# A change to a kernel

A Trainium2 kernel in Tile for eight cores. Each change is traced through the code before it is run; then its result is given, and at the end why.

## The inputs

From the reference program:

~~~python
D_MODEL = 2048
BATCH = 1
SEQ = 256
DEPTH = 2
CHUNK = 64
N_META = 16
N_A_LAYERS = DEPTH // 2
N_B_LAYERS = DEPTH - N_A_LAYERS
SSD_EXPAND = 2
SSD_D_INNER = SSD_EXPAND * D_MODEL
SSD_HEADDIM = 64
SSD_HEADS = SSD_D_INNER // SSD_HEADDIM
SSD_GROUPS = 8
SSD_HEADS_PER_GROUP = SSD_HEADS // SSD_GROUPS
SSD_STATE = 128
SSD_CONV = 4
SSD_CONV_DIM = SSD_D_INNER + 2 * SSD_GROUPS * SSD_STATE
SSD_IN_DIM = SSD_D_INNER + SSD_CONV_DIM + SSD_HEADS
SB_HEAD_DIM = 128
SB_HEADS = D_MODEL // SB_HEAD_DIM
SB_WIDTH = SB_HEADS * SB_HEAD_DIM
Q_BLOCK = 128
FFN_HIDDEN = -(-8 * D_MODEL // (3 * 256)) * 256
EPS = 1e-6
kernel_name = "yoco_ssd_stickbreaking_hybrid"
_drawn_inputs = setup_float32
def setup_float32(seed: int = 0) -> dict:
    key = jax.random.key(0)
    ks = jax.random.split(key, 24)
    f32 = jnp.float32
    def nrm(k, shape, scale):
        return jax.random.normal(k, shape, f32) * scale
    x = nrm(ks[0], (BATCH, SEQ, D_MODEL), 1.0)
    meta_tokens = nrm(ks[1], (N_META, D_MODEL), 1.0)
    norm_mix = 1.0 + nrm(ks[2], (DEPTH, D_MODEL), 0.02)
    norm_ffn = 1.0 + nrm(ks[3], (DEPTH, D_MODEL), 0.02)
    ssd_in_proj = nrm(ks[4], (N_A_LAYERS, D_MODEL, SSD_IN_DIM), D_MODEL ** -0.5)
    ssd_conv_w = nrm(ks[5], (N_A_LAYERS, SSD_CONV, SSD_CONV_DIM), SSD_CONV ** -0.5)
    ssd_conv_b = nrm(ks[6], (N_A_LAYERS, SSD_CONV_DIM), 0.02)
    dt0 = jnp.exp(jax.random.uniform(ks[7], (N_A_LAYERS, SSD_HEADS), f32,
                                     math.log(1e-3), math.log(1e-1)))
    ssd_dt_bias = dt0 + jnp.log(-jnp.expm1(-dt0))
    ssd_a_log = jnp.log(jax.random.uniform(ks[8], (N_A_LAYERS, SSD_HEADS), f32, 1.0, 16.0))
    ssd_d = 1.0 + nrm(ks[9], (N_A_LAYERS, SSD_HEADS), 0.02)
    ssd_norm = 1.0 + nrm(ks[10], (N_A_LAYERS, SSD_D_INNER), 0.02)
    ssd_out_proj = nrm(ks[11], (N_A_LAYERS, SSD_D_INNER, D_MODEL), SSD_D_INNER ** -0.5)
    kv_norm = 1.0 + nrm(ks[12], (D_MODEL,), 0.02)
    w_kv = nrm(ks[13], (D_MODEL, 2 * SB_WIDTH), D_MODEL ** -0.5)
    sb_w_q = nrm(ks[14], (N_B_LAYERS, D_MODEL, SB_WIDTH), D_MODEL ** -0.5)
    sb_w_o = nrm(ks[15], (N_B_LAYERS, SB_WIDTH, D_MODEL), SB_WIDTH ** -0.5)
    ffn_gate_up = nrm(ks[16], (DEPTH, D_MODEL, 2 * FFN_HIDDEN), D_MODEL ** -0.5)
    ffn_down = nrm(ks[17], (DEPTH, FFN_HIDDEN, D_MODEL), FFN_HIDDEN ** -0.5)
    final_norm = 1.0 + nrm(ks[18], (D_MODEL,), 0.02)
    return {"x": x, "meta_tokens": meta_tokens, "norm_mix": norm_mix, "norm_ffn": norm_ffn,
            "ssd_in_proj": ssd_in_proj, "ssd_conv_w": ssd_conv_w, "ssd_conv_b": ssd_conv_b,
            "ssd_dt_bias": ssd_dt_bias, "ssd_a_log": ssd_a_log, "ssd_d": ssd_d,
            "ssd_norm": ssd_norm, "ssd_out_proj": ssd_out_proj, "kv_norm": kv_norm,
            "w_kv": w_kv, "sb_w_q": sb_w_q, "sb_w_o": sb_w_o, "ffn_gate_up": ffn_gate_up,
            "ffn_down": ffn_down, "final_norm": final_norm}
def setup_float32(seed=0):
    import zlib
    import numpy as np
    out = dict(_drawn_inputs(seed))
    spreads = {}
    factors = {'norm_ffn': 3.654,
     'ssd_d': 4.469,
     'ssd_norm': 3.376,
     'kv_norm': 19.421,
     'final_norm': 8.083}
    for name, (base, spread) in spreads.items():
        noise = np.random.default_rng([zlib.crc32(name.encode()), seed]).standard_normal(out[name].shape)
        drawn = base * np.exp(spread * noise) if base else spread * noise
        out[name] = __import__('jax').numpy.asarray(drawn.astype(out[name].dtype))
    for name, factor in factors.items():
        out[name] = (out[name] * factor).astype(out[name].dtype)
    return out
def setup_inputs():
    return {k: jnp.asarray(v).astype(jnp.bfloat16) for k, v in setup_float32(0).items()}
~~~

## The kernel

This version passes the check below. Parts that the changes do not touch are left out, as marked.

~~~python
from contextlib import ExitStack
import ml_dtypes
import numpy as np
import concourse.bass as bass
from concourse import mybir
BF = mybir.dt.bfloat16
FH = mybir.dt.float16
F32 = mybir.dt.float32
AF = mybir.ActivationFunctionType
ALU = mybir.AluOpType
AX = ("core_a", "core_b", "hbm")
GROUPS = [list(range(8))]
EPS = 1e-6
L = 272
HALVES = ((0, 144), (144, 128))
CHUNKS = ((0, 16), (16, 128), (144, 128))
def input_shard_spec():
    return {
        "norm_ffn": (None, AX),
                "final_norm": (AX,),
        "ssd_norm": (None, AX),
        "ssd_d": (None, AX),
        "ssd_dt_bias": (None, AX),
        "ssd_a_log": (None, AX),
        "ssd_out_proj": (None, None, AX),
        "sb_w_q": (None, None, AX),
        "sb_w_o": (None, None, AX),
        "ffn_down": (None, None, AX),
    }
def const_table():
    i = np.arange(128)
    r, c = i[:, None], i[None, :]
    mats = [
        (r == c),
        (r <= c),
        (r > c),
        -(r >= c).astype(np.float32),
        (r < c),
        np.where(r >= c, -1e30, 0.0),
        np.full((128, 128), 1.0 / 2048.0),
        np.full((128, 128), -1.0),
        np.full((128, 128), 1.0),
    ]
    return np.concatenate([np.asarray(m, np.float32) for m in mats], axis=1).astype(
        ml_dtypes.bfloat16
    )
def kernel(tc, ins, outs):
    nc = tc.nc
    with ExitStack() as es:
        es.enter_context(tc.manual_schedule(engines={getattr(mybir.EngineType, e) for e in ("PE", "SP", "Activation", "DVE", "Pool")}))
        _body(tc, nc, ins, outs[0], es)
def _body(tc, nc, ins, out, es):
    V, S, P, T, SP = nc.vector, nc.scalar, nc.gpsimd, nc.tensor, nc.sync
    wp = es.enter_context(tc.sbuf_pool(name="wp", bufs=1))
    cp = es.enter_context(tc.sbuf_pool(name="cp", bufs=1))
    ap_ = es.enter_context(tc.sbuf_pool(name="act", bufs=1))
    pm = es.enter_context(tc.psum_pool(name="pm", bufs=4))
    pq = es.enter_context(tc.psum_pool(name="pq", bufs=4))
    early = ExitStack()
    tp = early.enter_context(tc.sbuf_pool(name="early", bufs=1))
    front = ExitStack()
    fp = front.enter_context(tc.sbuf_pool(name="front", bufs=1, side="right"))
    def acc():
        return pm.tile([128, 512], F32, name="ps_mm", tag="mm")
    def sm():
        return pq.tile([128, 512], F32, name="ps_sm", tag="sm")
    epst = cp.tile([128, 1], F32, name="epst")
    V.memset(epst[:], EPS)
    def ln_set():
        S.preload_act_table_set("natural_log_exp_and_others")
    def tanh_set():
        S.preload_act_table_set("exp_and_others")
    def rsqrt(dst, src, scale=1.0):
        S.activation(dst, src, AF.Ln, bias=epst[0 : dst.shape[0], :], scale=scale)
        S.activation(dst, dst, AF.Exp, scale=-0.5)
    def dep(later, earlier):
        tc.add_manual_dep(
            later.ins, earlier.ins.name,
            mybir.DependencyInfo(mybir.DependencyClass.Sync, mybir.DependencyReason.DATA),
            reason="weight pacing",
        )
    hist = []
    def wload(dst, src, pace=3):
        d = SP.dma_start(out=dst, in_=src)
        if pace and len(hist) >= pace:
            dep(d, hist[-pace])
        hist.append(d)
    blk = {}
    def open_block(outs, n):
        close_block()
        st = ExitStack()
        cc = st.enter_context(tc.collective(replica_groups=GROUPS, shared_outs=outs, sems=n))
        blk.update(st=st, cc=cc, k=0)
    def close_block():
        if blk.get("st"):
            blk["st"].close()
            blk["st"] = None
    def send(items):
        cc, k0 = blk["cc"], blk["k"]
        blk["k"] += len(items)
        incs = []
        for k, (d, s_, dims) in enumerate(items):
            f, r = dims.split(" ", 1)
            pat = f"R {dims} -> S {f} R {r}" if f != "1" else f"R p {r} -> S (R p) {r}"
            incs.append(cc.remote_dma_broadcast_einops(d, s_, remote_sem=cc.sems[k0 + k], repeat=pat))
        for k, (d, _, _) in enumerate(items):
            cc.wait_inc(cc.sems[k0 + k], incs[k], acquire=[d])
    xin = wp.tile([128, 3, 2048], BF, name="xin", tag="wgu1")
    xm, xt = xin[0:16, 2, :], xin[:, 0:2, :]
    SP.dma_start(out=xt[:, 0, :], in_=ins["x"][0, 0:128, :])
    SP.dma_start(out=xt[:, 1, :], in_=ins["x"][0, 128:256, :])
    SP.dma_start(out=xm, in_=ins["meta_tokens"][:, :])
    pid = SP.partition_id()
    gpid = P.partition_id()
    warm = fp.tile([128, 512], BF, name="warm", tag="pre")
    V.memset(warm[:], 0.0)
    pw = sm()
    for _ in range(14):
        T.matmul(pw[:], warm[:, 0:128], warm[:], start=True, stop=True)
    ln_set()
    ctab = nc.inline_tensor(const_table(), name="consts")
    ctv = ctab[:, :].rearrange("p (a f) -> p a f", f=128)
    cst = cp.tile([128, 9, 128], BF, name="cst")
    S.dma_start(out=cst[:, 0, :], in_=ctv[:, 0, :])
    IDN, TRI, U, NL, SU, NEG, MEAN, NONE, ONES = (cst[:, i, :] for i in range(9))
    stk = cp.tile([24, 128], BF, name="stk")
    stm = cp.tile([16, 128], BF, name="stm")
    stl = cp.tile([80, 128], BF, name="stl")
    def rows(ap):
        return ap.rearrange("(a p) -> a p", p=128)
    cw, cb = ins["ssd_conv_w"], ins["ssd_conv_b"]
    S.dma_start(out=stm[:], in_=rows(ins["norm_mix"][0, :]))
    for k in range(4):
        P.dma_start(out=stk[4 * k : 4 + 4 * k, :], in_=rows(cw[0, k, bass.ds(gpid * 512, 512)]))
    P.dma_start(out=stk[16:20, :], in_=cw[0, :, bass.ds(gpid * 128 + 4096, 128)])
    P.dma_start(out=stk[20:24, :], in_=cw[0, :, bass.ds(gpid * 128 + 5120, 128)])
    dtb = cp.tile([128, 8], BF, name="dtb")
    alog = cp.tile([128, 8], BF, name="alog")
    dsk = cp.tile([128, 4], BF, name="dsk")
    dv = ins["ssd_d"][0:1, :].rearrange("o (i h) -> o h i", h=2)
    with nc.allow_non_contiguous_dma(reason="8 head scalars"):
        P.dma_start(out=dsk[0:64, :], in_=dv[:, 0, :].to_broadcast([64, 4]))
        P.dma_start(out=dsk[64:128, :], in_=dv[:, 1, :].to_broadcast([64, 4]))
    cbr = cp.tile([1, 6, 128], BF, name="cbr")
    P.dma_start(
        out=cbr[:, 0:4, :], in_=cb[0:1, bass.ds(gpid * 512, 512)].rearrange("o (a p) -> o a p", p=128)
    )
    P.dma_start(out=cbr[:, 4, :], in_=cb[0:1, bass.ds(gpid * 128 + 4096, 128)])
    P.dma_start(out=cbr[:, 5, :], in_=cb[0:1, bass.ds(gpid * 128 + 5120, 128)])
    xo = fp.tile([128, 2, 256], BF, name="xo")
    xom = fp.tile([16, 256], BF, name="xom")
    P.dma_start(
        out=xo[:], in_=ins["x"][0, :, bass.ds(gpid * 256, 256)].rearrange("(t p) c -> p t c", p=128)
    )
    P.dma_start(out=xom[:], in_=ins["meta_tokens"][:, bass.ds(gpid * 256, 256)])
    gfin = cp.tile([128, 256], BF, name="gfin")
    P.dma_start(out=gfin[:], in_=ins["final_norm"][:].unsqueeze(0).to_broadcast([128, 256]))
    ip = ins["ssd_in_proj"][0].rearrange("(k p) c -> p k c", p=128)
    w_bc = wp.tile([128, 16, 264], BF, name="w_bc", tag="wbc")
    w_x = wp.tile([128, 16, 512], BF, name="w_x", tag="wx")
    w_z = wp.tile([128, 16, 512], BF, name="w_z", tag="wz")
    for q in range(4):
        ks = slice(4 * q, 4 * q + 4)
        wload(w_x[:, ks, :], ip[:, ks, bass.ds(pid * 512 + 4096, 512)], 0)
        if q == 1:
            SP.dma_start(out=w_bc[:, :, 256:264], in_=ip[:, :, bass.ds(pid * 8 + 10240, 8)])
            SP.dma_start(out=dtb[:], in_=ins["ssd_dt_bias"][0:1, :].to_broadcast([128, 8]))
            SP.dma_start(out=alog[:], in_=ins["ssd_a_log"][0:1, :].to_broadcast([128, 8]))
            SP.dma_start(out=cst[:, 1:9, :], in_=ctv[:, 1:9, :])
    for q in range(2):
        ks = slice(8 * q, 8 * q + 8)
        wload(w_bc[:, ks, 0:128], ip[:, ks, bass.ds(pid * 128 + 8192, 128)], 0)
    for q in range(2):
        ks = slice(8 * q, 8 * q + 8)
        wload(w_bc[:, ks, 128:256], ip[:, ks, bass.ds(pid * 128 + 9216, 128)], 0)
    for q in range(4):
        ks = slice(4 * q, 4 * q + 4)
        wload(w_z[:, ks, :], ip[:, ks, bass.ds(pid * 512, 512)], 0)
    SP.dma_start(out=stl[0:4, :], in_=ins["norm_ffn"][:, :].rearrange("l (a p) -> (l a) p", p=128))
    SP.dma_start(out=stl[4:8, :], in_=rows(ins["ssd_norm"][0, :]))
    SP.dma_start(out=stl[32:48, :], in_=rows(ins["kv_norm"][:]))
    SP.dma_start(out=stl[64:80, :], in_=rows(ins["norm_mix"][1, :]))
    w_out = wp.tile([128, 8, 4, 256], BF, name="w_out")
    wo_ = ins["ssd_out_proj"][0].rearrange("(r i p) c -> p r i c", i=4, p=128)
    for q in range(4):
        rs = slice(2 * q, 2 * q + 2)
        wload(w_out[:, rs], wo_[:, rs], 3)
    GC = ((0, 256), (256, 448))
    def load_gu(layer, gi):
        src = ins["ffn_gate_up"][layer].rearrange("(k p) c -> p k c", p=128)
        c0, cn = GC[gi]
        w = wp.tile([128, 16, 2, cn], BF, name=f"w_gu{layer}{gi}", tag=f"wgu{gi}")
        nq = 2 + 2 * gi
        for q in range(nq):
            ks = slice(16 // nq * q, 16 // nq * (q + 1))
            wload(w[:, ks, 0, :], src[:, ks, bass.ds(pid * 704 + c0, cn)])
            wload(w[:, ks, 1, :], src[:, ks, bass.ds(pid * 704 + 5632 + c0, cn)])
        return w
    def load_dn(layer, gate=None, gate3=None):
        w = dp.tile([128, 8, 6, 256], BF, name=f"w_dn{layer}", tag="wdn", bufs=1)
        src = ins["ffn_down"][layer].rearrange("(r f) c -> f r c", f=704)
        for i in range(5):
            wload(w[:, :, i, :], src[i * 128 : i * 128 + 128])
            if i == 0 and gate is not None:
                dep(hist[-1], gate)
            if i == 3 and gate3 is not None:
                dep(hist[-1], gate3)
        wload(w[0:64, :, 5, :], src[640:704])
        return w
    idf = cp.tile([128, 128], F32, name="idf")
    idh = cp.tile([128, 128], FH, name="idh")
    onef = cp.tile([8, 128], F32, name="onef")
    V.memset(onef[:], 1.0 / 2048.0)
    onr = cp.tile([1, 144], FH, name="onr")
    V.memset(onr[:], 1.0)
    gv = cp.tile([128, 80], F32, name="gv")
    gssd = cp.tile([128, 4], F32, name="gssd")
    dgd = tp.tile([128, 4, 128], BF, name="dgd")
    dskf = cp.tile([128, 4], F32, name="dskf")
    aneg = cp.tile([128, 8], F32, name="aneg")
    ss0 = cp.tile([128, 3, 2], F32, name="ss0")
    V.memset(ss0[:], 1.0)
    junk = fp.tile([128, 2048], BF, name="junk", tag="dgc")
    def square_v(dst, src, jk):
        V.scalar_tensor_tensor(jk, src, 1.0, src, op0=ALU.mult, op1=ALU.mult, accum_out=dst)
    def square_s(dst, src, jk):
        S.activation(jk, src, AF.Square, accum_out=dst)
    SQ = 1408
    r0 = cp.tile([128, 3], F32, name="r0")
    xn, xnm = xt.bitcast(FH), xm.bitcast(FH)
    def sq_row(dst, src, n):
        square_s(dst[:, 0:1], src[:, 0:SQ], junk[0:n, 0:SQ])
        square_v(dst[:, 1:2], src[:, SQ:], junk[0:n, SQ:])
    def norm_row(j, src, dst, n):
        sq_row(ss0[0:n, j, :], src, n)
        V.tensor_tensor(r0[0:n, j : j + 1], ss0[0:n, j, 0:1], ss0[0:n, j, 1:2], op=ALU.add)
        rsqrt(r0[0:n, j : j + 1], r0[0:n, j : j + 1], 1.0 / 2048.0)
        V.tensor_scalar(dst, src, r0[0:n, j : j + 1], None, op0=ALU.mult)
    uT = [fp.tile([128, 16, n], FH, name=f"uT{h}") for h, (t0, n) in enumerate(HALVES)]
    gc = cp.tile([128, 40], F32, name="gc")
    def transpose_in(src, m, dst):
        per = min(8, 1024 // m)
        for b in range(16 // per):
            pt = pq.tile([128, 1024], FH, name="pt", tag="sm")
            for k in range(per):
                kt = b * per + k
                T.transpose(pt[:, k * m : k * m + m], src[:, kt * 128 : kt * 128 + 128], idh[0:m, 0:m])
            if b == 0:
                V.tensor_tensor(
                    dst[:, b * per : b * per + per, :], pt[:, 0 : per * m].rearrange("p (k t) -> p k t", t=m),
                    gc[:, b * per : b * per + per].unsqueeze(2).to_broadcast([128, per, m]), op=ALU.mult,
                )
            else:
                for k in range(per):
                    kt = b * per + k
                    S.activation(dst[:, kt, :], pt[:, k * m : k * m + m], AF.Copy, scale=gc[:, kt : kt + 1])
    norm_row(1, xt[:, 0, :], xn[:, 0, :], 128)
    V.tensor_copy(idh[:], IDN)
    pst = pq.tile([128, 1024], BF, name="pst", tag="sm")
    T.transpose(pst[:, 0:16], stm[:], IDN[0:16, 0:16])
    V.tensor_copy(gc[:, 0:16], pst[:, 0:16])
    norm_row(2, xt[:, 1, :], xn[:, 1, :], 128)
    transpose_in(xn[:, 0, :], 128, uT[0][:, :, 16:144])
    norm_row(0, xm, xnm, 16)
    transpose_in(xn[:, 1, :], 128, uT[1][:])
    transpose_in(xnm, 16, uT[0][:, :, 0:16])
    w_gu0 = [load_gu(0, 0), load_gu(0, 1)]
    pre = fp.tile([128, 6, L + 3], FH, name="pre", tag="pre")
    V.memset(pre[:, :, 0:3], 0.0)
    dt8 = cp.tile([128, 3, 8], F32, name="dt8")
    dA = cp.tile([128, 3, 8], FH, name="dA")
    dtv = cp.tile([128, 3, 8], F32, name="dtv")
    dab = cp.tile([128, 3, 8], F32, name="dab")
    S.activation(aneg[:], alog[:], AF.Exp)
    V.tensor_scalar(aneg[:], aneg[:], -1.0, None, op0=ALU.mult)
    pd = sm()
    for j, (h, t0) in enumerate(((0, 0), (0, 16), (1, 0))):
        for kt in range(16):
            T.matmul(
                pd[:, 8 * j : 8 * j + 8], uT[h][:, kt, t0 : t0 + 128], w_bc[:, kt, 256:264],
                start=(kt == 0), stop=(kt == 15),
            )
    def b3(ap):
        return ap.unsqueeze(1).to_broadcast([128, 3, 8])
    V.tensor_tensor(dtv[:], pd[:, 0:24].rearrange("p (j h) -> p j h", h=8), b3(dtb[:]), op=ALU.add)
    S.activation(dab[:], dtv[:], AF.Abs)
    S.activation(dab[:], dab[:], AF.Exp, scale=-1.0)
    S.activation(dab[:], dab[:], AF.Ln, bias=1.0)
    V.scalar_tensor_tensor(dtv[:], dtv[:], 0.0, dab[:], op0=ALU.max, op1=ALU.add)
    V.tensor_scalar(dt8[:], dtv[:], 0.125, None, op0=ALU.mult)
    V.tensor_tensor(dA[:], dtv[:], b3(aneg[:]), op=ALU.mult)
    dgc = fp.tile([128, 4, 6, 128], BF, name="dgc", tag="dgc")
    pst = pq.tile([128, 1024], BF, name="pst3", tag="sm")
    T.transpose(pst[:, 0:24], stk[:], IDN[0:24, 0:24])
    V.tensor_copy(gc[:, 16:40], pst[:, 0:24])
    for i in (0, 1, 2, 3, 4, 5):
        for k in range(4):
            o = 16 + 4 * k + i if i < 4 else 32 + 4 * (i - 4) + k
            V.tensor_scalar(dgc[:, k, i, :], IDN, gc[:, o : o + 1], None, op0=ALU.mult)
    def bc_heads(ap, n, w):
        return ap.unsqueeze(2).to_broadcast([n, 8, w])
    dax, vv, dec, e1, e2 = {}, {}, {}, {}, {}
    el = None
    def prep(j):
        t0, n = CHUNKS[j]
        dax[j] = fp.tile([128, 8, 64], FH, name=f"dax{j}", tag="dax", bufs=2)
        V.tensor_copy(dax[j][0:n], bc_heads(dA[0:n, j, :], n, 64))
        vv[j] = fp.tile([128, 8, n], FH, name=f"vv{j}", tag="vv" if j else "vv0", bufs=1)
        P.tensor_tensor(
            vv[j][0:n], bc_heads(dA[0:n, j, :], n, n),
            TRI[0:n, 0:n].unsqueeze(1).to_broadcast([n, 8, n]), op=ALU.mult,
        )
    prep(0)
    prep(1)
    def decays(j):
        t0, n = CHUNKS[j]
        daxf = dax[j][:].rearrange("p h d -> p (h d)")
        if j > 0:
            pe = sm()
            for i in range(4):
                T.matmul(
                    pe[:, i * n : i * n + n], daxf[0:n, i * 128 : i * 128 + 128], TRI[0:n, 0:n],
                    start=True, stop=True,
                )
            e1[j] = tp.tile([128, 4, n], FH, name=f"e1{j}")
            S.activation(e1[j][:], pe[:, 0 : 4 * n].rearrange("p (i q) -> p i q", q=n), AF.Exp)
        if j < 2:
            p2 = sm()
            T.matmul(p2[0:n, 0:8], U[0:n, 0:n], dA[0:n, j, :], start=True, stop=True)
            e2[j] = tp.tile([128, 8], F32, name=f"e2{j}")
            S.activation(e2[j][0:n, :], p2[0:n, 0:8], AF.Exp)
        dec[j] = tp.tile([128, 8, n], FH, name=f"dec{j}")
        for hh in range(2):
            pseg = sm()
            hs = slice(4 * hh, 4 * hh + 4)
            pv = pseg[0:n, 0 : 4 * n].rearrange("p (h q) -> p h q", q=n)
            T.matmul(pv, U[0:n, 0:n], vv[j][0:n, hs, :], start=True, stop=True)
            S.activation(dec[j][0:n, hs, :], pv, AF.Exp)
        if j == 1:
            nonlocal el
            pl = sm()
            T.matmul(pl[:, 0:512], ONES[0:n, :], daxf[0:n, :], start=True, stop=True)
            el = tp.tile([128, 512], FH, name="el")
            S.activation(el[:], pl[:, 0:512], AF.Exp)
    act = [tp.tile([128, 6, n], FH, name=f"act{h}") for h, (t0, n) in enumerate(HALVES)]
    zg = [tp.tile([128, 4, n], FH, name=f"zg{h}") for h, (t0, n) in enumerate(HALVES)]
    def in_tile(i, h):
        t0, n = HALVES[h]
        ps = acc()
        for kt in range(16):
            w = (
                w_x[:, kt, i * 128 : i * 128 + 128]
                if i < 4
                else w_bc[:, kt, (i - 4) * 128 : (i - 4) * 128 + 128]
            )
            T.matmul(ps[:, 0:n], w, uT[h][:, kt, :], start=(kt == 0), stop=(kt == 15))
        if i % 2:
            S.copy(pre[:, i, 3 + t0 : 3 + t0 + n], ps[:, 0:n])
        else:
            V.tensor_copy(pre[:, i, 3 + t0 : 3 + t0 + n], ps[:, 0:n])
    def silu2(dst, src, n):
        th = fp.tile([128, 144], F32, name="th", bufs=2)
        S.activation(th[:, 0:n], src, AF.Tanh, scale=0.5)
        V.scalar_tensor_tensor(dst, th[:, 0:n], 1.0, src, op0=ALU.add, op1=ALU.mult)
    def conv(i, h):
        t0, n = HALVES[h]
        pc = sm()
        T.matmul(pc[:, 0:n], cbr[:, i, :], onr[:, 0:n], start=True, stop=False)
        for k in range(4):
            T.matmul(
                pc[:, 0:n], dgc[:, k, i, :], pre[:, i, t0 + k : t0 + k + n], start=False, stop=(k == 3)
            )
        silu2(act[h][:, i, :], pc[:, 0:n], n)
    def z_tile(i, h):
        z_act(i, h, z_mm(i, h))
    def z_act(i, h, ps):
        n = HALVES[h][1]
        silu2(zg[h][:, i, :], ps[:, 0:n], n)
    def z_mm(i, h):
        t0, n = HALVES[h]
        ps = acc()
        for kt in range(16):
            T.matmul(
                ps[:, 0:n], w_z[:, kt, i * 128 : i * 128 + 128], uT[h][:, kt, :],
                start=(kt == 0), stop=(kt == 15),
            )
        return ps
    mine_g = [ap_.tile([128, 4, n], FH, name=f"mg{h}", tag=f"mg{h}") for h, (t0, n) in enumerate(HALVES)]
    recv_g = [ap_.tile([128, 8, 4, n], FH, name=f"rg{h}", tag=f"rg{h}") for h, (t0, n) in enumerate(HALVES)]
    xd, bt, Sst, gt = {}, {}, {}, {}
    for h in range(2):
        gt[h] = tp.tile([128, 4, HALVES[h][1]], F32, name=f"gt{h}")
    def ssd_in(j):
        t0, n = CHUNKS[j]
        h = 0 if j < 2 else 1
        sl = slice(t0 - HALVES[h][0], t0 - HALVES[h][0] + n)
        px = pq.tile([128, 1024], FH, name="px", tag="sm")
        for i in range(4):
            T.transpose(px[0:n, i * 128 : i * 128 + 128], act[h][:, i, sl], idh[:])
        if j < 2:
            T.transpose(px[0:n, 512:640], act[h][:, 4, sl], idh[:])
        pcb = sm()
        T.matmul(pcb[0:n, 0:n], act[h][:, 4, sl], act[h][:, 5, sl], start=True, stop=True)
        cbm = tp.tile([128, 128], FH, name="cbm", bufs=1)
        V.tensor_tensor(cbm[0:n, 0:n], pcb[0:n, 0:n], TRI[0:n, 0:n], op=ALU.mult)
        xd[j] = tp.tile([128, 8, 64], FH, name=f"xd{j}", tag=f"xd{j % 2}")
        V.tensor_tensor(
            xd[j][0:n], px[0:n, 0:512].rearrange("p (h d) -> p h d", d=64),
            bc_heads(dt8[0:n, j, :], n, 64), op=ALU.mult,
        )
        V.tensor_tensor(
            dec[j][0:n], dec[j][0:n],
            cbm[0:n, 0:n].unsqueeze(1).to_broadcast([n, 8, n]), op=ALU.mult,
        )
        if j < 2:
            bt[j] = tp.tile([128, 128], FH, name=f"bt{j}")
            S.copy(bt[j][0:n, :], px[0:n, 512:640])
    def ssd_y(j):
        t0, n = CHUNKS[j]
        h = 0 if j < 2 else 1
        sl = slice(t0 - HALVES[h][0], t0 - HALVES[h][0] + n)
        py = acc()
        for i in range(4):
            T.matmul(
                py[:, i * n : i * n + n], dgd[:, i, :], act[h][:, i, sl],
                start=(i == 0), stop=False, skip_group_check=True,
            )
        if j > 0:
            pof = sm()
            for i in range(4):
                T.matmul(
                    pof[:, i * n : i * n + n], Sst[j - 1][:, i * 128 : i * 128 + 128], act[h][:, 5, sl],
                    start=True, stop=True,
                )
        for hd in range(8):
            po = (hd % 2) * 64
            T.matmul(
                py[po : po + 64, (hd // 2) * n : (hd // 2) * n + n], xd[j][0:n, hd, :], dec[j][0:n, hd, :],
                start=False, stop=True, skip_group_check=True,
            )
        pyv = py[:, 0 : 4 * n].rearrange("p (i q) -> p i q", q=n)
        g_ = gt[h][:, :, sl]
        if j > 0:
            V.tensor_tensor(g_, e1[j][:], pof[:, 0 : 4 * n].rearrange("p (i q) -> p i q", q=n), op=ALU.mult)
            V.tensor_tensor(g_, g_, pyv, op=ALU.add)
            return lambda: V.tensor_tensor(g_, g_, zg[h][:, :, sl], op=ALU.mult)
        return lambda: V.tensor_tensor(g_, pyv, zg[h][:, :, sl], op=ALU.mult)
    def ssd_state(j):
        t0, n = CHUNKS[j]
        xe = tp.tile([128, 8, 64], FH, name="xe", tag="xe", bufs=1)
        P.tensor_tensor(xe[0:n], xd[j][0:n], bc_heads(e2[j][0:n, :], n, 64), op=ALU.mult)
        ps = sm()
        T.matmul(ps[:, 0:512], bt[j][0:n, :], xe[0:n].rearrange("p h d -> p (h d)"), start=True, stop=True)
        Sst[j] = tp.tile([128, 512], FH, name=f"Sst{j}")
        if j == 0:
            V.tensor_copy(Sst[j][:], ps[:, 0:512])
        else:
            P.tensor_tensor(el[:], el[:], Sst[0][:], op=ALU.mult)
            V.tensor_tensor(Sst[j][:], el[:], ps[:, 0:512], op=ALU.add)
    sqg = {}
    def gate_sq(h):
        ln_set()
        sqg[h] = tp.tile([128, 4, 144], BF, name="sq", tag="sq", bufs=1)
        S.activation(sqg[h][:, :, 0 : HALVES[h][1]], gt[h][:], AF.Square)
    def gate_send(h):
        n = HALVES[h][1]
        pn = sm()
        for i in range(4):
            T.matmul(pn[:, 0:n], MEAN, sqg[h][:, i, 0:n], start=(i == 0), stop=(i == 3))
        rg = tp.tile([128, 144], F32, name="rgn", bufs=1)
        rsqrt(rg[:, 0:n], pn[:, 0:n])
        tanh_set()
        for i in range(4):
            V.scalar_tensor_tensor(
                mine_g[h][:, i, :], gt[h][:, i, :], gssd[:, i : i + 1], rg[:, 0:n],
                op0=ALU.mult, op1=ALU.mult,
            )
        send([(recv_g[h][:], mine_g[h][:], "p i c")])
    def stream_tiles(name, ns, sstag):
        rh = [ap_.tile([128, 8, 2, n], BF, name=f"{name}{h}", tag=f"h0{h}") for h, n in enumerate(ns)]
        rs = [ap_.tile([8, n], F32, name=f"{name}ss{h}", tag=f"ss{sstag}{h}") for h, n in enumerate(ns)]
        return rh, rs
    rh1, rs1 = stream_tiles("h1", (144, 128), 1)
    open_block([t[:] for t in recv_g + rh1 + rs1], 6)
    in_tile(0, 0)
    in_tile(1, 0)
    in_tile(2, 0)
    decays(0)
    in_tile(3, 0)
    decays(1)
    prep(2)
    in_tile(0, 1)
    decays(2)
    tanh_set()
    pst = pq.tile([128, 1024], BF, name="pst2", tag="sm")
    for b in range(3):
        m = (8, 16, 16)[b]
        T.transpose(pst[:, 32 * b : 32 * b + m], stl[32 * b : 32 * b + m, :], IDN[32 * b : 32 * b + m, 32 * b : 32 * b + m])
        V.tensor_copy(gv[:, 32 * b : 32 * b + m], pst[:, 32 * b : 32 * b + m])
    V.tensor_scalar(gssd[:], gv[:, 4:8], 0.5, None, op0=ALU.mult)
    V.tensor_copy(idf[:], IDN)
    V.tensor_scalar(dskf[:], dsk[:], 0.5, None, op0=ALU.mult)
    for i in range(4):
        V.tensor_scalar(dgd[:, i, :], IDN, dskf[:, i : i + 1], None, op0=ALU.mult)
    hres = cp.tile([128, 2, L], F32, name="hres", tag="he")
    for a in range(2):
        pt = pq.tile([128, 1024], BF, name="pt", tag="sm")
        cs = slice(a * 128, a * 128 + 128)
        T.transpose(pt[:, 0:16], xom[:, cs], IDN[0:16, 0:16])
        T.transpose(pt[:, 16:144], xo[:, 0, cs], IDN)
        T.transpose(pt[:, 144:272], xo[:, 1, cs], IDN)
        V.tensor_copy(hres[:, a, :], pt[:, 0:L])
    in_tile(4, 0)
    conv(0, 0)
    in_tile(5, 0)
    for i in (1, 2, 3, 4):
        conv(i, 0)
    conv(5, 0)
    in_tile(1, 1)
    ssd_in(0)
    ssd_in(1)
    in_tile(2, 1)
    in_tile(3, 1)
    ssd_state(0)
    for i in range(4):
        z_tile(i, 0)
    ssd_y(0)()
    ssd_y(1)()
    in_tile(4, 1)
    conv(0, 1)
    in_tile(5, 1)
    gate_sq(0)
    ssd_state(1)
    gate_send(0)
    for i in (1, 2, 3, 4, 5):
        conv(i, 1)
    z_tile(0, 1)
    z_tile(1, 1)
    ssd_in(2)
    z_tile(2, 1)
    ps = z_mm(3, 1)
    g1 = ssd_y(2)
# ... lines 543 to 545 left out
    front.close()
    dp = es.enter_context(tc.sbuf_pool(name="dn", bufs=1, side="right", reuse_waits="tile"))
    def finish_half(ps2, hf, hin, hout, n, g, rh, rs, scale):
        sq = ap_.tile([128, 2, 144], BF, name="sqh", tag="sqh")
        mh = ap_.tile([128, 2, n], BF, name="mh", tag=f"mh{hf}")
        for a in range(2):
            V.scalar_tensor_tensor(hout[:, a, :], ps2[a], scale, hin[:, a, :], op0=ALU.mult, op1=ALU.add)
            if g is None:
                V.tensor_copy(mh[:, a, :], hout[:, a, :])
            else:
                V.tensor_scalar(mh[:, a, :], hout[:, a, :], gv[:, g + a : g + a + 1], None, op0=ALU.mult)
        send([(rh[hf][:], mh[:], "p a c")])
        P.tensor_tensor(sq[:, :, 0:n], hout, hout, op=ALU.mult)
        def tail():
            pn = sm()
            for a in range(2):
                T.matmul(pn[0:1, 0:n], ONES[:, 0:1], sq[:, a, 0:n], start=(a == 0), stop=(a == 1))
            ms = ap_.tile([1, n], F32, name="ms", tag=f"ms{hf}")
            V.tensor_copy(ms[:], pn[0:1, 0:n])
            send([(rs[hf][:], ms[:], "1 c")])
        return tail
    def row_scale(rs, n, tanh=True):
        pn = sm()
        T.matmul(pn[:, 0:n], onef[:], rs[:], start=True, stop=True)
        R = lt.tile([128, n], F32, name="R", tag="R")
        ln_set()
        rsqrt(R[:], pn[:, 0:n])
        if tanh:
            tanh_set()
        return R
    w_kv = wp.tile([128, 16, 2, 256], BF, name="w_kv", tag="wx")
    wk = ins["w_kv"].rearrange("(k p) c -> p k c", p=128)
    for q in range(2):
        ks = slice(8 * q, 8 * q + 8)
        for s_ in range(2):
            wload(w_kv[:, ks, s_, :], wk[:, ks, bass.ds(pid * 256 + s_ * 2048, 256)])
    class Ffn:
        def __init__(self, layer, w, rh, rs, ns):
            self.layer, self.w, self.rh, self.rs, self.ns = layer, w, rh, rs, ns
            self.wm = wp.tile([128, 16, 2, 64], BF, name=f"w_mix{layer}", tag="wbc")
            self.r3 = [ap_.tile([128, 8, 3, n], FH, name=f"r3{layer}{h}", tag=f"rg{h}") for h, n in enumerate(ns)]
            self.r2 = [ap_.tile([128, 8, 2, n], FH, name=f"r2{layer}{h}", tag=f"r2{h}") for h, n in enumerate(ns)]
            self.r1 = [ap_.tile([64, 8, n], FH, name=f"r1{layer}{h}", tag=f"r1{h}") for h, n in enumerate(ns)]
            self.m3 = [lt.tile([128, 3, n], FH, name="m3", tag=f"m3{h}", bufs=1) for h, n in enumerate(ns)]
            self.m2 = [lt.tile([128, 2, n], FH, name="m2", tag=f"m2{h}", bufs=1) for h, n in enumerate(ns)]
            self.m1 = [lt.tile([64, n], FH, name="m1", tag=f"m1{h}", bufs=1) for h, n in enumerate(ns)]
        def mix(self):
            for s_ in range(2):
                V.tensor_copy(self.wm[:, :, s_, :], self.w[1][:, :, s_, 384:448])
        def unit(self, hf, i):
            n = self.ns[hf]
            ps = acc()
            if i == 5:
# ... lines 599 to 603 left out
                R = self.R
                g_, u_, m, R1, R2 = ps[0:64, 0:n], ps[64:128, 0:n], 64, R[0:64, :], R[64:128, :]
                dst = self.m1[hf][:]
            else:
# ... lines 608 to 616 left out
                R = self.R
                g_, u_, m, R1, R2 = ps[:, 0:n], ps[:, n : 2 * n], 128, R[:], R[:]
                dst = self.m3[hf][:, i, :] if i < 3 else self.m2[hf][:, i - 3, :]
            gr = lt.tile([128, 144], F32, name="gr")
            ur = lt.tile([128, 144], F32, name="ur")
            th = lt.tile([128, 144], F32, name="thf")
# ... lines 623 to 627 left out
        def send3(self, hf):
            send([(self.r3[hf][:], self.m3[hf][:], "p i c")])
        def send2(self, hf):
            send([(self.r1[hf][:], self.m1[hf][:], "p c"), (self.r2[hf][:], self.m2[hf][:], "p i c")])
        def kpairs(self, hf):
            for r in range(8):
                for i in range(3):
                    yield r, i, 128, self.r3[hf][:, r, i, :]
            for r in range(8):
                yield r, 5, 64, self.r1[hf][:, r, :]
            for r in range(8):
                for i in range(2):
                    yield r, 3 + i, 128, self.r2[hf][:, r, i, :]
    h1 = cp.tile([128, 2, L], F32, name="h1", tag="ho")
    def out_proj(hf, between=None):
        t0, n = HALVES[hf]
        p2 = []
# ... lines 645 to 658 left out
    early.close()
    lt = es.enter_context(tc.sbuf_pool(name="late", bufs=2, reuse_waits="tile"))
    tail = out_proj(1)
    f0 = Ffn(0, w_gu0, rh1, rs1, (144, 128))
# ... lines 663 to 670 left out
    w_qo = wp.tile([128, 2, 16, 256], BF, name="w_qo", tag="wz")
# ... lines 672 to 682 left out
    h2 = cp.tile([128, 2, L], F32, name="h2", tag="he")
    rh2, rs2 = stream_tiles("h2", (144, 128), 2)
    def down0(hf):
        t0, n = HALVES[hf]
        ps = acc()
# ... lines 688 to 698 left out
    mine_o = [ap_.tile([128, 2, 128], FH, name=f"mo{h}", tag=f"mg{h}") for h in range(2)]
    recv_o = [ap_.tile([128, 8, 2, 128], FH, name=f"ro{h}", tag=f"rg{h}") for h in range(2)]
    def scale_kv(k0, k1):
        for kt in range(k0, k1):
            V.tensor_scalar(w_kv[:, kt].bitcast(FH), w_kv[:, kt], gv[:, 32 + kt : 33 + kt], None, op0=ALU.mult)
    def scale_q(k0, k1):
        for kt in range(k0, k1):
            S.activation(w_qo[:, 0, kt].bitcast(FH), w_qo[:, 0, kt], AF.Copy, scale=gv[:, 64 + kt : 65 + kt])
# ... lines 707 to 726 left out
    kT = lt.tile([128, 2, L], FH, name="kT", bufs=1)
    vT = lt.tile([128, 2, L], FH, name="vT", bufs=1)
    qT = lt.tile([128, 2, 256], FH, name="qT", bufs=1)
    vt = lt.tile([128, 3, 256], FH, name="vt", bufs=1)
    Rk = {}
    def kq(hf):
        t0, n = HALVES[hf]
        sl = slice(t0, t0 + n)
        q0 = 16 if hf == 0 else 0
        for hd in range(2):
# ... lines 737 to 743 left out
            if hd == 0:
                R = Rk[hf] = row_scale(rs2[hf], n, False)
# ... lines 746 to 758 left out
    def vproj(hf):
        t0, n = HALVES[hf]
        R = Rk[hf]
# ... lines 762 to 771 left out
    def v_tok(hf):
        for j in ((0, 1), (2,))[hf]:
            t0, n = CHUNKS[j]
            pv = pq.tile([128, 1024], FH, name="pv", tag="sm")
            for hd in range(2):
                T.transpose(pv[0:n, hd * 128 : hd * 128 + 128], vT[:, hd, t0 : t0 + n], idh[:])
            V.tensor_copy(vt[0:n, j, :], pv[0:n, 0:256])
    sp, att = {}, {}
    def att_z(hf):
# ... lines 781 to 783 left out
        tiles = list(range(hf + 2))
        for j in tiles:
# ... lines 786 to 792 left out
            ab[j] = lt.tile([128, 256], F32, name="aab", tag=f"aab{j}", bufs=1)
# ... lines 794 to 796 left out
            s_ = lt.tile([128, 2, 128], FH, name="spt", tag=f"sp{j}{hf}", bufs=1)
# ... lines 798 to 806 left out
    def att_e(hf):
        qs = slice(hf * 128, hf * 128 + 128)
        tiles = list(range(hf + 2))
        for j in reversed(tiles):
# ... lines 811 to 822 left out
            a_ = lt.tile([128, 2, 128], FH, name="att", tag=f"att{j}", bufs=1)
            S.activation(a_[0:n].rearrange("p h q -> p (h q)"), pE[0:n, 0:256], AF.Exp)
            att[j] = a_
    def att_o(hf):
        tiles = list(range(hf + 2))
        po = acc()
        for hd in range(2):
            for j in reversed(tiles):
                n = CHUNKS[j][1]
                T.matmul(
                    po[:, hd * 128 : hd * 128 + 128], vt[0:n, j, hd * 128 : hd * 128 + 128],
                    att[j][0:n, hd, :], start=(j == tiles[-1]), stop=(j == 0),
                )
        V.tensor_copy(mine_o[hf][:].rearrange("p h q -> p (h q)"), po[:, 0:256])
        send([(recv_o[hf][:], mine_o[hf][:], "p h c")])
    h3 = cp.tile([128, 2, 256], F32, name="h3", tag="ho")
# ... lines 839 to 884 left out
    recv_f = [ap_.tile([128, 8, 129], F32, name=f"rf{h}", tag=f"h0{h}") for h in range(2)]
    open_block([f1.r3[1][:], recv_f[0][:], f1.r1[1][:], f1.r2[1][:]], 4)
    h3t = cp.tile([128, 2, 256], F32, name="h3t", tag="he")
    for t in range(2):
        pt = sm()
# ... lines 890 to 892 left out
    def down1(hf):
        ps = acc()
        ks = list(f1.kpairs(hf))
        for kk, (r, i, m, src) in enumerate(ks):
            T.matmul(ps[:, 0:256], src, w_dn1[0:m, r, i, :], start=(kk == 0), stop=(kk == len(ks) - 1))
        h4 = lt.tile([128, 256], F32, name="h4", bufs=1)
        V.scalar_tensor_tensor(h4[:], ps[:, 0:256], 0.5, h3t[:, hf, :], op0=ALU.mult, op1=ALU.add)
        mf = ap_.tile([128, 129], F32, name=f"mf{hf}", tag=f"mh{hf}")
        jk = lt.tile([128, 256], BF, name="jk", bufs=1)
        S.activation(jk[:], h4[:], AF.Square, accum_out=mf[:, 128:129])
        V.tensor_tensor(mf[:, 0:128].bitcast(BF), h4[:], gfin[:], op=ALU.mult)
        send([(recv_f[hf][:], mf[:], "p c")])
    def final(hf):
        st = lt.tile([128, 1], F32, name="st")
# ... lines 907 to 911 left out
        fo = ap_.tile([128, 8, 256], BF, name="fo", tag=f"rg{hf}")
# ... lines 913 to 935 left out
~~~

## The check

Each version is built for the chip and then run in the instruction-level simulator with its race detector on. The run must end, and the outputs must be finite and agree with the reference within bounds. A version can fail by a data race, a semaphore race, a deadlock, NaN or inf, wrong values, a read of memory that it has not written, or a refusal by the build. The simulator fills memory that was never written with NaN and refuses most reads of bytes that still belong to an earlier tile. Tile gives a tile its slot at its first write; tiles of one tag take their slots in the order in which the code first writes them, while other ready work may be reordered; a deadlock over slots is found when the kernel is built. The race detector takes semaphore waits and drains, with what follows from them, as order. Queue order serves between TensorE's matmuls and transposes, except in the row-tile case below; on another engine it does not order a compute instruction's write after an earlier compute instruction's read, whatever the distance. It also counts as data races, when nothing orders them, two engines on one PSUM bank and 32-partition quadrant, reads included; two matmuls from different row tiles of one tiling mode into one bank and quadrant; and two Pool instructions in which different Q7 cores both read or both write the same 16 partitions, the cores being counted from each operand's start partition. A wait on an engine's compute instruction covers its earlier compute instructions. Most reads of SBUF or PSUM bytes last written under another tensor's name are refused, padding included.

## Change 1, to the kernel above

~~~diff
--- before.py
+++ after.py
@@ -40,6 +40,7 @@
         np.full((128, 128), 1.0 / 2048.0),
         np.full((128, 128), -1.0),
         np.full((128, 128), 1.0),
+        (r // 8 == c // 8),
     ]
     return np.concatenate([np.asarray(m, np.float32) for m in mats], axis=1).astype(
         ml_dtypes.bfloat16
@@ -106,24 +107,26 @@
         for k, (d, _, _) in enumerate(items):
             cc.wait_inc(cc.sems[k0 + k], incs[k], acquire=[d])
     xin = wp.tile([128, 3, 2048], BF, name="xin", tag="wgu1")
-    xm, xt = xin[0:16, 2, :], xin[:, 0:2, :]
+    xm, xt = xin[:, 2, 0:256], xin[:, 0:2, :]
     SP.dma_start(out=xt[:, 0, :], in_=ins["x"][0, 0:128, :])
     SP.dma_start(out=xt[:, 1, :], in_=ins["x"][0, 128:256, :])
-    SP.dma_start(out=xm, in_=ins["meta_tokens"][:, :])
+    SP.dma_start(out=xm, in_=ins["meta_tokens"][:, :].rearrange("t (q c) -> (t q) c", q=8))
     pid = SP.partition_id()
     gpid = P.partition_id()
     warm = fp.tile([128, 512], BF, name="warm", tag="pre")
     V.memset(warm[:], 0.0)
-    pw = sm()
-    for _ in range(14):
-        T.matmul(pw[:], warm[:, 0:128], warm[:], start=True, stop=True)
+    pw = pm.tile([128, 512], F32, name="ps_w", tag="mm")
+    def warmup(k):
+        for _ in range(k):
+            T.matmul(pw[:], warm[:, 0:128], warm[:], start=True, stop=True)
+    warmup(13)
     ln_set()
     ctab = nc.inline_tensor(const_table(), name="consts")
     ctv = ctab[:, :].rearrange("p (a f) -> p a f", f=128)
-    cst = cp.tile([128, 9, 128], BF, name="cst")
-    S.dma_start(out=cst[:, 0, :], in_=ctv[:, 0, :])
-    IDN, TRI, U, NL, SU, NEG, MEAN, NONE, ONES = (cst[:, i, :] for i in range(9))
-    stk = cp.tile([24, 128], BF, name="stk")
+    cst = cp.tile([128, 10, 128], BF, name="cst")
+    S.dma_start(out=cst[:, 0:10:9, :], in_=ctv[:, 0:10:9, :])
+    IDN, TRI, U, NL, SU, NEG, MEAN, NONE, ONES, BLK = (cst[:, i, :] for i in range(10))
+    stk = cp.tile([30, 128], BF, name="stk")
     stm = cp.tile([16, 128], BF, name="stm")
     stl = cp.tile([80, 128], BF, name="stl")
     def rows(ap):
@@ -134,6 +137,9 @@
         P.dma_start(out=stk[4 * k : 4 + 4 * k, :], in_=rows(cw[0, k, bass.ds(gpid * 512, 512)]))
     P.dma_start(out=stk[16:20, :], in_=cw[0, :, bass.ds(gpid * 128 + 4096, 128)])
     P.dma_start(out=stk[20:24, :], in_=cw[0, :, bass.ds(gpid * 128 + 5120, 128)])
+    P.dma_start(out=stk[24:28, :], in_=rows(cb[0, bass.ds(gpid * 512, 512)]))
+    P.dma_start(out=stk[28:29, :], in_=cb[0:1, bass.ds(gpid * 128 + 4096, 128)])
+    P.dma_start(out=stk[29:30, :], in_=cb[0:1, bass.ds(gpid * 128 + 5120, 128)])
     dtb = cp.tile([128, 8], BF, name="dtb")
     alog = cp.tile([128, 8], BF, name="alog")
     dsk = cp.tile([128, 4], BF, name="dsk")
@@ -141,12 +147,6 @@
     with nc.allow_non_contiguous_dma(reason="8 head scalars"):
         P.dma_start(out=dsk[0:64, :], in_=dv[:, 0, :].to_broadcast([64, 4]))
         P.dma_start(out=dsk[64:128, :], in_=dv[:, 1, :].to_broadcast([64, 4]))
-    cbr = cp.tile([1, 6, 128], BF, name="cbr")
-    P.dma_start(
-        out=cbr[:, 0:4, :], in_=cb[0:1, bass.ds(gpid * 512, 512)].rearrange("o (a p) -> o a p", p=128)
-    )
-    P.dma_start(out=cbr[:, 4, :], in_=cb[0:1, bass.ds(gpid * 128 + 4096, 128)])
-    P.dma_start(out=cbr[:, 5, :], in_=cb[0:1, bass.ds(gpid * 128 + 5120, 128)])
     xo = fp.tile([128, 2, 256], BF, name="xo")
     xom = fp.tile([16, 256], BF, name="xom")
     P.dma_start(
@@ -211,8 +211,6 @@
     idh = cp.tile([128, 128], FH, name="idh")
     onef = cp.tile([8, 128], F32, name="onef")
     V.memset(onef[:], 1.0 / 2048.0)
-    onr = cp.tile([1, 144], FH, name="onr")
-    V.memset(onr[:], 1.0)
     gv = cp.tile([128, 80], F32, name="gv")
     gssd = cp.tile([128, 4], F32, name="gssd")
     dgd = tp.tile([128, 4, 128], BF, name="dgd")
@@ -220,7 +218,7 @@
     aneg = cp.tile([128, 8], F32, name="aneg")
     ss0 = cp.tile([128, 3, 2], F32, name="ss0")
     V.memset(ss0[:], 1.0)
-    junk = fp.tile([128, 2048], BF, name="junk", tag="dgc")
+    junk = fp.tile([128, 2048], BF, name="junk")
     def square_v(dst, src, jk):
         V.scalar_tensor_tensor(jk, src, 1.0, src, op0=ALU.mult, op1=ALU.mult, accum_out=dst)
     def square_s(dst, src, jk):
@@ -237,7 +235,7 @@
         rsqrt(r0[0:n, j : j + 1], r0[0:n, j : j + 1], 1.0 / 2048.0)
         V.tensor_scalar(dst, src, r0[0:n, j : j + 1], None, op0=ALU.mult)
     uT = [fp.tile([128, 16, n], FH, name=f"uT{h}") for h, (t0, n) in enumerate(HALVES)]
-    gc = cp.tile([128, 40], F32, name="gc")
+    gc = cp.tile([128, 46], F32, name="gc")
     def transpose_in(src, m, dst):
         per = min(8, 1024 // m)
         for b in range(16 // per):
@@ -261,9 +259,28 @@
     V.tensor_copy(gc[:, 0:16], pst[:, 0:16])
     norm_row(2, xt[:, 1, :], xn[:, 1, :], 128)
     transpose_in(xn[:, 0, :], 128, uT[0][:, :, 16:144])
-    norm_row(0, xm, xnm, 16)
+    warmup(3)
+    ssm = cp.tile([128, 1], F32, name="ssm")
+    square_s(ssm[:], xm, junk[:, 0:256])
+    V.tensor_copy(idf[:], IDN)
+    blkf = fp.tile([128, 128], F32, name="blkf")
+    V.tensor_copy(blkf[:], BLK)
+    pb = sm()
+    T.matmul(pb[:, 0:1], blkf[:], ssm[:], start=True, stop=True)
+    rm = cp.tile([128, 1], F32, name="rm")
+    rsqrt(rm[:], pb[:, 0:1], 1.0 / 2048.0)
+    V.tensor_scalar(xnm, xm, rm[:], None, op0=ALU.mult)
+    warmup(4)
     transpose_in(xn[:, 1, :], 128, uT[1][:])
-    transpose_in(xnm, 16, uT[0][:, :, 0:16])
+    pt = pq.tile([128, 1024], FH, name="pt", tag="sm")
+    for a in range(2):
+        T.transpose(pt[:, a * 128 : a * 128 + 128], xnm[:, a * 128 : a * 128 + 128], idh[:])
+    for a in range(2):
+        V.tensor_tensor(
+            uT[0][:, a:16:2, 0:16], pt[:, a * 128 : a * 128 + 128].rearrange("p (t q) -> p q t", q=8),
+            gc[:, a:16:2].unsqueeze(2).to_broadcast([128, 8, 16]), op=ALU.mult,
+        )
+    warmup(3)
     w_gu0 = [load_gu(0, 0), load_gu(0, 1)]
     pre = fp.tile([128, 6, L + 3], FH, name="pre", tag="pre")
     V.memset(pre[:, :, 0:3], 0.0)
@@ -289,14 +306,9 @@
     V.scalar_tensor_tensor(dtv[:], dtv[:], 0.0, dab[:], op0=ALU.max, op1=ALU.add)
     V.tensor_scalar(dt8[:], dtv[:], 0.125, None, op0=ALU.mult)
     V.tensor_tensor(dA[:], dtv[:], b3(aneg[:]), op=ALU.mult)
-    dgc = fp.tile([128, 4, 6, 128], BF, name="dgc", tag="dgc")
     pst = pq.tile([128, 1024], BF, name="pst3", tag="sm")
-    T.transpose(pst[:, 0:24], stk[:], IDN[0:24, 0:24])
-    V.tensor_copy(gc[:, 16:40], pst[:, 0:24])
-    for i in (0, 1, 2, 3, 4, 5):
-        for k in range(4):
-            o = 16 + 4 * k + i if i < 4 else 32 + 4 * (i - 4) + k
-            V.tensor_scalar(dgc[:, k, i, :], IDN, gc[:, o : o + 1], None, op0=ALU.mult)
+    T.transpose(pst[:, 0:30], stk[:], IDN[0:30, 0:30])
+    V.tensor_copy(gc[:, 16:46], pst[:, 0:30])
     def bc_heads(ap, n, w):
         return ap.unsqueeze(2).to_broadcast([n, 8, w])
     dax, vv, dec, e1, e2 = {}, {}, {}, {}, {}
@@ -344,6 +356,10 @@
             S.activation(el[:], pl[:, 0:512], AF.Exp)
     act = [tp.tile([128, 6, n], FH, name=f"act{h}") for h, (t0, n) in enumerate(HALVES)]
     zg = [tp.tile([128, 4, n], FH, name=f"zg{h}") for h, (t0, n) in enumerate(HALVES)]
+    cv = {}
+    def tap(i, k):
+        o = 16 + 4 * k + i if i < 4 else 32 + 4 * (i - 4) + k
+        return gc[:, o : o + 1]
     def in_tile(i, h):
         t0, n = HALVES[h]
         ps = acc()
@@ -354,23 +370,23 @@
                 else w_bc[:, kt, (i - 4) * 128 : (i - 4) * 128 + 128]
             )
             T.matmul(ps[:, 0:n], w, uT[h][:, kt, :], start=(kt == 0), stop=(kt == 15))
-        if i % 2:
-            S.copy(pre[:, i, 3 + t0 : 3 + t0 + n], ps[:, 0:n])
-        else:
-            V.tensor_copy(pre[:, i, 3 + t0 : 3 + t0 + n], ps[:, 0:n])
+        S.copy(pre[:, i, 3 + t0 : 3 + t0 + n], ps[:, 0:n])
+        cv[i, h] = fp.tile([128, 144], F32, name="cv", bufs=3)
+        S.activation(
+            cv[i, h][:, 0:n], ps[:, 0:n], AF.Identity, scale=tap(i, 3), bias=gc[:, 40 + i : 41 + i]
+        )
     def silu2(dst, src, n):
         th = fp.tile([128, 144], F32, name="th", bufs=2)
         S.activation(th[:, 0:n], src, AF.Tanh, scale=0.5)
         V.scalar_tensor_tensor(dst, th[:, 0:n], 1.0, src, op0=ALU.add, op1=ALU.mult)
     def conv(i, h):
         t0, n = HALVES[h]
-        pc = sm()
-        T.matmul(pc[:, 0:n], cbr[:, i, :], onr[:, 0:n], start=True, stop=False)
-        for k in range(4):
-            T.matmul(
-                pc[:, 0:n], dgc[:, k, i, :], pre[:, i, t0 + k : t0 + k + n], start=False, stop=(k == 3)
+        c = cv[i, h][:, 0:n]
+        for k in range(3):
+            V.scalar_tensor_tensor(
+                c, pre[:, i, t0 + k : t0 + k + n], tap(i, k), c, op0=ALU.mult, op1=ALU.add
             )
-        silu2(act[h][:, i, :], pc[:, 0:n], n)
+        silu2(act[h][:, i, :], c, n)
     def z_tile(i, h):
         z_act(i, h, z_mm(i, h))
     def z_act(i, h, ps):
@@ -489,16 +505,20 @@
     in_tile(3, 0)
     decays(1)
     prep(2)
-    in_tile(0, 1)
+    in_tile(4, 0)
     decays(2)
     tanh_set()
+    conv(0, 0)
+    conv(1, 0)
+    in_tile(5, 0)
+    conv(2, 0)
+    conv(3, 0)
     pst = pq.tile([128, 1024], BF, name="pst2", tag="sm")
     for b in range(3):
         m = (8, 16, 16)[b]
         T.transpose(pst[:, 32 * b : 32 * b + m], stl[32 * b : 32 * b + m, :], IDN[32 * b : 32 * b + m, 32 * b : 32 * b + m])
         V.tensor_copy(gv[:, 32 * b : 32 * b + m], pst[:, 32 * b : 32 * b + m])
     V.tensor_scalar(gssd[:], gv[:, 4:8], 0.5, None, op0=ALU.mult)
-    V.tensor_copy(idf[:], IDN)
     V.tensor_scalar(dskf[:], dsk[:], 0.5, None, op0=ALU.mult)
     for i in range(4):
         V.tensor_scalar(dgd[:, i, :], IDN, dskf[:, i : i + 1], None, op0=ALU.mult)
@@ -510,30 +530,32 @@
         T.transpose(pt[:, 16:144], xo[:, 0, cs], IDN)
         T.transpose(pt[:, 144:272], xo[:, 1, cs], IDN)
         V.tensor_copy(hres[:, a, :], pt[:, 0:L])
-    in_tile(4, 0)
-    conv(0, 0)
-    in_tile(5, 0)
-    for i in (1, 2, 3, 4):
-        conv(i, 0)
+    z_tile(0, 0)
+    conv(4, 0)
+    z_tile(1, 0)
     conv(5, 0)
-    in_tile(1, 1)
+    z_tile(2, 0)
+    z_tile(3, 0)
     ssd_in(0)
     ssd_in(1)
-    in_tile(2, 1)
-    in_tile(3, 1)
+    in_tile(4, 1)
+    in_tile(5, 1)
+    conv(4, 1)
     ssd_state(0)
-    for i in range(4):
-        z_tile(i, 0)
+    in_tile(0, 1)
+    conv(5, 1)
     ssd_y(0)()
     ssd_y(1)()
-    in_tile(4, 1)
+    in_tile(1, 1)
     conv(0, 1)
-    in_tile(5, 1)
     gate_sq(0)
     ssd_state(1)
+    in_tile(2, 1)
     gate_send(0)
-    for i in (1, 2, 3, 4, 5):
-        conv(i, 1)
+    conv(1, 1)
+    in_tile(3, 1)
+    conv(2, 1)
+    conv(3, 1)
     z_tile(0, 1)
     z_tile(1, 1)
     ssd_in(2)
~~~

### Trace

1. The hunks, in order.
 - `const_table` gains a tenth matrix, `(r // 8 == c // 8)`.
 - `xm` becomes `xin[:, 2, 0:256]`, loaded as (t q) c. `pw` moves from tag "sm" to tag "mm", and `warmup(k)` can be called again.
 - `cst` has 10 matrices. ACT loads indices 0 and 9, and `BLK` is added.
 - `stk` grows to 30 rows by three Pool DMAs of the conv bias. `cbr` and `onr` go.
 - `junk` no longer shares tag "dgc". `gc` has 46 columns.
 - The meta row norm is rebuilt with `ssm`, `blkf`, `pb` and `rm`, then two transposes into `uT[0][:, a:16:2, 0:16]`. `idf` is written earlier.
 - `dgc` and its diagonal builds go. `gc[:, 16:46]` comes from `stk`.
 - `in_tile` copies to `pre` on ACT and writes a new tile "cv" (`bufs=3`). `conv` runs on VectorE.
 - The calls of `in_tile`, `conv` and `z_tile` are put in a new order.

2. Constants. `cst[:, 0:10:9, :]` names indices 0 and 9. The later `cst[:, 1:9, :]` on SP fills 1 to 8. All ten are written before use: `IDN` and `BLK` by the first DMA, and `ONES` (index 8) by the second. Closed.

3. Meta tokens. Partition 8t+q holds features 256q to 256q+255 of token t. `square_s(ssm[:], xm, junk[:, 0:256])` gives one partial sum per partition. `blkf` sums each group of eight, so `pb[8t+q, 0]` is the whole sum of token t, and it is divided by 2048 in `rsqrt`. Does `accum_out` need a zeroed target? `mf[:, 128:129]` in `down1` takes one unset, so it overwrites. Both matmul operands are fp32 in SBUF and the output is in PSUM; these are legal.

4. Transposed meta. For a = 0 and 1, `pt` column a*128 + 8t + q, row c, holds feature 256q + 128a + c, which is kt = 2q + a. The view "p (t q) -> p q t" is [128, 8, 16]. `uT[0][:, a:16:2, 0:16]` has kt = a, a+2, ..., a+14, which are eight values, and `gc[:, a:16:2]` has the same eight. For q = 0, 3, 7 with a = 1, kt is 1, 7, 15. The 2-byte transposes write even unit-step runs, and the strided 2-byte PSUM read is element aligned. The values are right.

5. Warm-up. Can `pw`, held until the last `warmup(3)`, block something? Tag "mm" has four slots and the next `acc()` is in `in_tile(0, 0)`, after that call. `pre` takes the slot of `warm` at `V.memset(pre[:, :, 0:3], 0.0)`, also after it. Neither wait points forward.

6. Taps. `stk` rows 0-15 give `gc` 16-31, rows 16-19 give 32-35, rows 20-23 give 36-39, rows 24-29 give 40-45. `tap(0, 0)` is 16, `tap(3, 3)` is 31, `tap(4, 0)` is 32, `tap(5, 3)` is 39. The bias `40 + i` covers 40 to 45. The `in_tile` term with `tap(i, 3)` is the current token, and `conv` adds `pre` at t0+0, +1, +2, which are the three earlier ones. For h = 1, `pre` columns 144 to 146 come from the first half or its copy. The arithmetic agrees with the removed matmuls.

7. Operands. `AF.Identity` with [128,1] fp32 `scale` and `bias`: the Trainium skill (ScalarE: Activation LUTs) allows per-partition pointers and states that cheap functions such as identity appear in every set. `conv` reads `pre` (fp16), `cv` (fp32) and a fp32 scalar, all SBUF starting at partition 0. Nothing illegal.

8. Space. "front" loses the 6144-byte "dgc" slot and gains `junk` 4096, `blkf` 512 and `cv` 3 x 576 = 1728, in all +192 bytes per partition. The pool "cp" loses `cbr` and `onr` (1824) and gains about 300. No growth of note.

9. The slots of "cv". The line is `cv[i, h] = fp.tile([128, 144], F32, name="cv", bufs=3)`. The name does not vary, so all twelve tiles share one tag with three slots, as "th" does with two. A slot is freed only after the last accessor of its tile. Those accessors are the three VectorE steps of `conv(i, h)`, the ACT `AF.Tanh` of `silu2`, and the last VectorE step reading `src`.
 The main order by hand:
 - `in_tile(0, 0)`: cv[0,0] takes slot 0; free 2.
 - `in_tile(1, 0)`: slot 1; free 1.
 - `in_tile(2, 0)`: slot 2; free 0.
 - `decays(0)`: touches no cv.
 - `in_tile(3, 0)`: cv[3,0] is the fourth; none is free.
 - `decays(1)`, `prep(2)`, `in_tile(4, 0)` (a fifth), `decays(2)`, `tanh_set()`.
 - `conv(0, 0)`: the first release.
 The question is whether a release can come before the fourth write. Releasing cv[0,0] needs `S.activation(th[:, 0:n], src, AF.Tanh, scale=0.5)` from `conv(0, 0)`, an ACT instruction written after the ACT instruction that writes cv[3,0].

10. Can reordering lift `conv(0, 0)` ahead? Its data (`pre`, `gc`, cv[0,0]) are ready after `in_tile(0, 0)`. But the kernel enters `tc.manual_schedule(engines=...)` for "PE", "SP", "Activation", "DVE" and "Pool", which reads as taking each engine's order from the code. On ACT the write of cv[3,0] then sits ahead of the tanh that must finish before its slot is free. ACT is strict FIFO in the Trainium skill (TensorE: Matmul & The Clock Gate), so the later tanh cannot pass a waiting activation. The wait closes a cycle on ACT itself. If the scheduler were free to lift ready work, the cycle would be avoidable, and that is the remaining doubt.

11. The second half, for completeness. After `conv(5, 0)` all are free. `in_tile(4, 1)` and `in_tile(5, 1)` hold two, and `conv(4, 1)` frees one. `in_tile(0, 1)` makes two, and `conv(5, 1)` frees one. `in_tile(1, 1)` makes two, and `conv(0, 1)` frees one. `in_tile(2, 1)` makes two, then `conv(1, 1)`, `in_tile(3, 1)`, `conv(2, 1)`, `conv(3, 1)`. Three slots suffice there; only the first half, with five tiles open before any conv, overruns.

12. Remaining order. `ssd_in(0)` needs `act[0]` 0 to 5, all convolved before it. `ssd_in(2)` needs `act[1]`, whose six convs precede it. `dgd` and `zg[0]` precede `ssd_y(0)`, and `gssd` precedes `gate_send(0)`. `acc()` tiles are each consumed in their own call. The omitted lines 543 to 545 follow all of this.

13. Weighing. Numbers, operands and space hold in the printed lines. The one fault is the tag "cv": five live tiles in three slots, with the needed release behind the blocked write on the same queue. It does not depend on timing if ACT keeps the written order. The forecast is a deadlock over slots, found at the build, first met at `in_tile(3, 0)`.

Verdict before the run: it deadlocks (chance of passing: 12 in 100).

### Result

The version deadlocked.

~~~text
concourse.bass_interp.DeadlockException: Deadlock detected!
Tile cv_505 (needed by I-506, InstActivation from kernel.py::375) is waiting for a slot of tag 'cv' (without tag= or offset=, a tile's tag is its name) of pool 'front' (bufs=3); all of that tag's slots are held by cv_434, cv_454, cv_474.
Tile ps_sm_525 (needed by I-526, InstMatmult from kernel.py::354) is waiting for a slot of tag 'sm' of pool 'pq' (bufs=4); all of that tag's slots are held by ps_sm_507, ps_sm_514, ps_sm_519, ps_sm_522.
Tile w_kv_1100 (needed by I-1101, InstDMACopy from kernel.py::85) is waiting for a slot of tag 'wx' of pool 'wp' (bufs=1); all of that tag's slots are held by w_x_171.
If the tiles on a line above must be live at the same time, raise bufs= for their tag or give some of them another tag.
Core 0, ins I-513, InstActivation from kernel.py::338 deadlocked waiting for instruction I-506, InstActivation from kernel.py::375 to start in instruction I-513
Core 0, ins I-517, InstActivation from kernel.py::343 deadlocked waiting for instruction I-513, InstActivation from kernel.py::338 to start in instruction I-517
Core 0, ins I-521, InstActivation from kernel.py::350 deadlocked waiting for instruction I-517, InstActivation from kernel.py::343 to start in instruction I-521
Core 0, ins I-524, InstActivation from kernel.py::350 deadlocked waiting for instruction I-521, InstActivation from kernel.py::350 to start in instruction I-524
Core 0, ins I-528, InstActivation from kernel.py::356 deadlocked waiting for instruction I-526, InstMatmult from kernel.py::354 to complete in instruction I-528
Core 0, ins I-528, InstActivation from kernel.py::356 deadlocked waiting for instruction I-524, InstActivation from kernel.py::350 to start in instruction I-528
Core 0, ins I-534, InstMatmult from kernel.py::372 deadlocked waiting for instruction I-526, InstMatmult from kernel.py::354 to start in instruction I-534
[cut]
~~~

## Trying a fix

Steps 9 and 10 found it: cv_505, needed by I-506 at line 375, is cv[3,0]; cv_434, cv_454 and cv_474 are cv[0,0] to cv[2,0]. The "sm" and "wx" lines follow from I-506. Five tiles precede conv(0, 0), so the tag needs five slots; earlier tanh calls would precede `tanh_set()`.

~~~diff
--- before.py
+++ after.py
@@ -372,5 +372,5 @@
             T.matmul(ps[:, 0:n], w, uT[h][:, kt, :], start=(kt == 0), stop=(kt == 15))
         S.copy(pre[:, i, 3 + t0 : 3 + t0 + n], ps[:, 0:n])
-        cv[i, h] = fp.tile([128, 144], F32, name="cv", bufs=3)
+        cv[i, h] = fp.tile([128, 144], F32, name="cv", bufs=5)
         S.activation(
             cv[i, h][:, 0:n], ps[:, 0:n], AF.Identity, scale=tap(i, 3), bias=gc[:, 40 + i : 41 + i]
~~~

Five slots hold cv[0,0] to cv[4,0]; conv(0, 0) and conv(1, 0) then release two before cv[5,0], and the second half never holds more than three. Two slots add 1152 bytes per partition, so "front" is up 1344, while "cp" is down about 1472, so the total stays under the passing kernel's. The remaining risk is a second fault behind this one, in the new order or the meta row path; neither shows one in the printed lines. Chance of passing: 87 in 100.

The patched version passed the check.

The run confirms that five slots suffice: the build ends, and the rebuilt meta row norm, the taps and the new call order pass the check; it was not run on a chip. The patch cures the fault, adds no order and keeps the whole change. It costs two more slots, 1152 bytes per partition of "front"; the run printed no space total. Keeping three slots would take more than calling `conv(0, 0)` before `in_tile(3, 0)`: `conv(1, 0)` would also have to come before `in_tile(4, 0)`, and `conv(2, 0)` before `in_tile(5, 0)`. That order is untested.

## Why change 1 failed

The rule: on an engine held to written order, a write that finds all `bufs` slots of its tag held must not stand ahead of an instruction that the release of its slot needs, directly or through other engines. It comes from `tc.manual_schedule` and from slots being freed only after a tile's last accessor. Before the change `conv` accumulated in `pc`, taken and consumed in its own call, and `in_tile` left only its slice of the one tile `pre`, so no rotating slot stayed open between the two.

On a chip. The build stops while the instructions are being ordered, so no program exists and nothing reaches a chip.

The trace in hindsight. The forecast was right. Step 9 decided it, by counting the slots of "cv" up to the fourth write in `in_tile(3, 0)` and placing the first release in `conv(0, 0)`. Recounted, five tiles are open there and at most two at a time in the second half, as steps 9 and 11 have it; the space figures of step 8 (6144, 4096, 512 and 1728 bytes, in all +192) also hold. The doubt left open in step 10, whether `conv(0, 0)` could be lifted ahead, is settled by the message: ACT instructions wait in written order. The patched version differs in `bufs` alone, so the new meta-token norm, the taps and the call order behind steps 3 to 7 and 12 pass. One sentence of step 12 is false, without harm: the `acc()` tiles are not all consumed in their own call, since `ps = z_mm(3, 1)` leaves its tile open across `g1 = ssd_y(2)`, and the tile of `ssd_y(0)` is read only by the lambda that it returns; the four slots of "mm" hold these.

To carry over. When a change splits a producer and its consumer into calls that are reordered around a rotating tag, count at each write the tiles of the tag that are still held. Where they fill `bufs`, check whether the release that the write waits for needs, directly or through other engines, an instruction queued behind that write on its manually scheduled engine.
